# A change to a kernel

A Trainium2 kernel in raw Bass. Each change is traced through the code before it is run; then its result is given, and at the end why.

## The inputs

From the reference program:

~~~python
D_MODEL = 1024
BATCH = 1
SEQ = 1024
DEPTH = 2
GRID_W = 64
CTX_LEN = 256
N_EVEN = (DEPTH + 1) // 2
N_ODD = DEPTH // 2
EPS = 1e-6
CHUNK = 128
A_WIDTH = D_MODEL // 2
A_GROUPS = 4
A_GROUP_W = A_WIDTH // A_GROUPS
B_WIDTH = D_MODEL // 2
B_CH = 16
B_GROUPS = B_WIDTH // B_CH
B_STATE = 64
EVEN_IN = 3 * A_WIDTH + 2 * B_WIDTH
EVEN_MIX = A_WIDTH + B_WIDTH
HEAD_DIM = 128
N_Q = D_MODEL // HEAD_DIM
N_KV = 2
Q_PER_KV = N_Q // N_KV
C_WIDTH = N_Q * HEAD_DIM
KV_WIDTH = N_KV * HEAD_DIM
ODD_IN = 2 * C_WIDTH + 2 * KV_WIDTH
Q_BLOCK = 128
ROPE_THETA = 10000.0
ROPE_PAIRS = HEAD_DIM // 4
kernel_name = "hybrid_gmlp_s5_gqa_prefix_trunk"
~~~

The reference program's inputs, by name, type and shape:

~~~text
x: float32 [1, 1024, 1024]
c: float32 [1, 1024]
ctx: float32 [1, 256, 1024]
c_ctx: float32 [1024]
norm_g: float32 [2, 1024]
w_mod: float32 [2, 1024, 3072]
b_mod: float32 [2, 3072]
we_in: float32 [1, 1024, 2560]
we_out: float32 [1, 1024, 1024]
gm_v_g: float32 [1, 512]
gm_w_s: float32 [1, 4, 128, 128]
gm_b_s: float32 [1, 4, 128]
s5_lam_re: float32 [1, 2, 32, 64]
s5_lam_im: float32 [1, 2, 32, 64]
s5_log_dt: float32 [1, 2, 32]
s5_b_re: float32 [1, 2, 32, 64, 16]
s5_b_im: float32 [1, 2, 32, 64, 16]
s5_c_re: float32 [1, 2, 32, 16, 64]
s5_c_im: float32 [1, 2, 32, 16, 64]
s5_d: float32 [1, 512]
s5_w_glu: float32 [1, 512, 512]
s5_b_glu: float32 [1, 512]
wo_in: float32 [1, 1024, 2560]
wo_out: float32 [1, 1024, 1024]
q_norm_g: float32 [1, 128]
k_norm_g: float32 [1, 128]
final_g: float32 [1024]
~~~

## The kernel

This version passes the check below. Parts that the changes do not touch are left out, as marked.

~~~python
import math
from contextlib import ExitStack
import numpy as np
from concourse import mybir
F32 = mybir.dt.float32
F32R = mybir.dt.float32r
I32 = mybir.dt.int32
ACT = mybir.ActivationFunctionType
ALU = mybir.AluOpType
AX = mybir.AxisListType
P = 128
D = 1024
KT = D // P
NCTX, SEQ = 256, 1024
TOK = NCTX + SEQ
CT, LT = NCTX // P, SEQ // P
TT = CT + LT
EPS = 1e-6
# ... lines 19 to 21 left out
G = 32
HC = 16
NS = 64
# ... lines 25 to 30 left out
SLOT = 4096
NSLOT = 3
QC = 256
# ... lines 34 to 42 stand in the diff
            return es.enter_context(nc.sbuf_tensor(name, [P, n], dt))
        def sem(name):
            return es.enter_context(nc.semaphore(name))
        bop_d = nc.dram_tensor("bop_scratch", (2, P, 2, 16, P), F32, kind="Internal").ap()
        ct_d = nc.dram_tensor("cop_t_scratch", (4, P, 3, 8, P), F32, kind="Internal").ap()
        gate_d = nc.dram_tensor("gate_scratch", (LT, NKV, P, HPK, P), F32, kind="Internal").ap()
        x1_d = nc.dram_tensor("x1_scratch", (SEQ, D), F32, kind="Internal").ap()
        def region(name, n, *layouts):
            got = []
            for i, parts in enumerate(layouts):
# ... lines 53 to 65 left out
        RC, c_lo, Vh, ot_hi_c = region("region_c", 10240, [("c_lo", 0, 10240)], [("v_hi", 0, 2560), ("ot_hi_c", 6144, 3072)])
# ... lines 67 to 70 left out
        shared = sb("shared", 3072)
        ident = sb("ident", P)
        small = sb("small", 336)
        L8 = sb("lam8", P)
        rt = sb("rec_tmp", P)
        ps = es.enter_context(nc.psum_tensor("ps", [P, 8, 512], F32))
# ... lines 77 to 85 left out
        NCOL = 84
        colv = sm(NCOL)
# ... lines 88 to 96 left out
        epsc, onec = sm(1), sm(1)
# ... lines 98 to 114 left out
        Kraw = RB[:, 0:2560].rearrange("p (t f) -> p t f", f=256)
        gst = RB[:, 0:1024].rearrange("p (a n) -> p a n", a=2)
# ... lines 117 to 126 stand in the diff
        Yl = RC[:, 0:4096].rearrange("p (g s c) -> p g s c", s=CH, c=HC)
        Yc = RC[:, 4096:8192].rearrange("p (g s c) -> p g s c", s=CH, c=HC)
        hperm = RC[:, 8192:10240].rearrange("p (k t) -> p k t", t=NCTX)
        mixT = RC[:, :].rearrange("p (k t) -> p k t", t=TOK)
        qTh, qTl = (q.rearrange("p (i h q) -> p i h q", i=2, q=P) for q in (qTh, qTl))
        nm = nm.rearrange("p (i n) -> p i n", i=2)
        PF = [RC[:, a:a + 512] for a in (2560, 9216, 9728)] + [gst[:, 0], gst[:, 1]]
        Vl, Vh = (q.rearrange("p (t f) -> p t f", f=256) for q in (Vl, Vh))
        psum_p = RC[:, 3072:4096].rearrange("p (i n) -> p i n", i=2)
        GR = RC[:, 4096:4608]
        gbuf = RC[:, 5120:6144].rearrange("p (i n) -> p i n", i=2)
        OTh = [(ot_hi_a[:, D * t:D * t + D] if t < 5 else ot_hi_c[:, D * (t - 5):D * (t - 4)]).rearrange("p (h q) -> p h q", q=P)
               for t in range(LT)]
        fjunk = RC[:, 0:1024]
        zt = RA[:, 5120:7168].rearrange("p (a n) -> p a n", a=8)
        braw = RD[:, 0:1024].rearrange("p (r g h) -> p r g h", r=2, h=HC)
        cltmp = RD[:, 0:576].rearrange("p (g k o) -> p g k o", g=4, o=HC)
        BB = RD[:, 1024:2048].rearrange("p (r g h) -> p r g h", r=2, h=HC)
        Cx = RD[:, 2048:3072].rearrange("p (r g h) -> p r g h", r=2, h=HC)
# ... lines 146 to 161 left out
        shc = cutter(shared, 3072)
        lamr, lami, ldt = shc(G), shc(G), shc(G)
        s5t = [shc(G) for _ in range(24)]
        ki, kj = shc(G).bitcast(I32), shc(G).bitcast(I32)
        LP = shc(9 * 64).rearrange("p (k r g) -> p k r g", r=2, g=G)
        LPc = shc(9 * 64).rearrange("p (k r g) -> p k r g", r=2, g=G)
        LPb = shc(8 * 64).rearrange("p (k r g) -> p k r g", r=2, g=G)
        gtb = shared[:, 0:2048].rearrange("p (c f) -> p c f", c=2)
        wsT = shared[:, 2048:2560].rearrange("p (g q) -> p g q", g=4)
        bsb = shared[:, 2560:3072]
        fgb = shared[:, 1024:2048]
        qjunk = shared[:, 2304:2560]
        qss, qms, qrs = (shared[:, 2048 + 84 * i:2132 + 84 * i] for i in range(3))
        s_ld_const, s_ld_par, s_ld_b, s_ld_v, s_ld_ws, s_ld_bs = (
# ... lines 176 to 193 stand in the diff
            sem("vn_ok"), sem("vg_ok"), sem("bl_ok"), sem("bl_tr"), sem("bl_ev"), sem("cl_ok"))
        s_cop_out, s_k_mm, s_k_ev, s_t_in, s_t_out, s_par_dead = (
            sem("cop_out"), sem("k_mm"), sem("k_ev"), sem("t_in"), sem("t_out"), sem("par_dead"))
        s_hperm_ok, s_xs_mm, s_xs_eva, s_xs_evd, s_ws_tr, s_ws_ev = (
            sem("hperm_ok"), sem("xs_mm"), sem("xs_eva"), sem("xs_evd"), sem("ws_tr"), sem("ws_ev"))
        s_u_tr, s_u_ev, s_b_mm, s_b_evf, s_b_evb, s_gt_tr = (
            sem("u_tr"), sem("u_ev"), sem("b_mm"), sem("b_evf"), sem("b_evb"), sem("gt_tr"))
        s_gt_ev, s_rec, s_rec_ok, s_f_mm, s_f_ev, s_ga_ok = (
            sem("gt_ev"), sem("rec"), sem("rec_ok"), sem("f_mm"), sem("f_ev"), sem("ga_ok"))
        s_gm_mm, s_gm_ok, s_hn_f, s_hn_b, s_c_mm, s_c_ev = (
            sem("gm_mm"), sem("gm_ok"), sem("hn_f"), sem("hn_b"), sem("c_mm"), sem("c_ev"))
        s_y1_tr, s_y1_eva, s_y1_evd, s_y2_tr, s_y2_eva, s_y2_evd = (
            sem("y1_tr"), sem("y1_eva"), sem("y1_evd"), sem("y2_tr"), sem("y2_eva"), sem("y2_evd"))
        s_glu_mm, s_glu_sg, s_glu_ok, s_o_mm, s_o_t = (
            sem("glu_mm"), sem("glu_sg"), sem("glu_ok"), sem("o_mm"), sem("o_t"))
        s_o_ok, s_kv_mm, s_kv_ev, s_q_mm, s_q_ev, s_g_mm = (
            sem("o_ok"), sem("kv_mm"), sem("kv_ev"), sem("q_mm"), sem("q_ev"), sem("g_mm"))
        s_g_ev, s_k_ok, s_q_ok, s_kt_tr, s_kt_hi, s_kt_lo = (
            sem("g_ev"), sem("k_ok"), sem("q_ok"), sem("kt_tr"), sem("kt_hi"), sem("kt_lo"))
        s_hd_sq, s_hd_rt, s_ones = (
            sem("hd_sq"), sem("hd_rt"), sem("ones"))
        s_a_qT, s_a_qh, s_a_ql, s_a_mx, s_a_max, s_a_nt, s_a_nm = (
            sem("a_qT"), sem("a_qh"), sem("a_ql"), sem("a_mx"), sem("a_max"), sem("a_nt"), sem("a_nm"))
        s_a_ri, s_a_rt = sem("a_ri"), sem("a_rt")
        s_v_hi, s_v_lo, s_a_ph, s_a_pld, s_a_plp = (
            sem("v_hi"), sem("v_lo"), sem("a_ph"), sem("a_pld"), sem("a_plp"))
        s_a_s, s_a_p, s_a_sum, s_a_sm, s_a_gr, s_a_pv, s_a_o = (
            sem("a_s"), sem("a_p"), sem("a_sum"), sem("a_sm"), sem("a_gr"), sem("a_pv"), sem("a_o"))
        s_z_mm, s_z_t, s_z_ok, s_fin_sq, s_fin_rt, s_fin_g = (
            sem("z_mm"), sem("z_t"), sem("z_ok"), sem("fin_sq"), sem("fin_rt"), sem("fin_g"))
        s_bop_out = [sem(f"bop_out{i}") for i in range(2)]
        ld_x = [sem(f"ld_x{i}") for i in range(5)]
        w_in = [sem(f"w_in{i}") for i in range(NSLOT)]
        M = [("mod0", b) for b in range(6)] + [("mod1", b) for b in range(6)]
# ... lines 228 to 233 left out
        uses = [u for u, _ in early] + late
        slots = [i for _, i in early] + [2 - i % NSLOT for i in range(len(late))]
        place = {u: (slots[i], slots[:i].count(slots[i])) for i, u in enumerate(uses)}
        before = {u: ([None] + [w for w in uses[:i] if place[w][0] == place[u][0]])[-1] for i, u in enumerate(uses)}
        done_when = {M[m]: (s_mod_tr, m + 1) for m in range(12)}
        done_when |= {("v", 0): (s_v_mm, TT), ("xs", 0): (s_xs_mm, CH + 2), ("u", 0): (s_f_mm, 12), ("ga", 0): (s_f_mm, 24),
                      ("gb", 0): (s_f_mm, 36), ("glu", 0): (s_glu_mm, 12)}
        done_when |= {("bop", b): (s_b_mm, 16 * (b + 1)) for b in range(2)}
# ... lines 242 to 245 left out
        source = {"v": (we_in, W), "xs": (we_in, 3 * W), "u": (we_in, 0), "ga": (we_in, 2 * W), "gb": (we_in, 4 * W),
                  "mod0": (w_mod[0:1], 0), "mod1": (w_mod[1:2], 0), "out0": (we_out, 0), "out1": (wo_out, 0),
                  "kv": (wo_in, D), "q": (wo_in, 0), "gate": (wo_in, D + 512)}
# ... lines 249 to 253 left out
        def slot_raw(u):
            return slot(u)[:, 0:SLOT // 2].rearrange("p (k n) -> p k n", n=QC)
# ... lines 256 to 265 stand in the diff
            return (s_a_plp, n) if m % TT in on_pool else (s_a_pld, m + 1 - n)
        block = es.enter_context(nc.Block())
        @block.sync
        def _(sp):
            def ring_load(kind, b):
                u = (kind, b)
                if before[u]:
                    sp.wait_ge(*done_when[before[u]])
                dst = slot(u)
                if kind == "bop":
                    if b == 0:
                        sp.wait_ge(s_bop_out[0], 16 * 8)
                        sp.wait_ge(s_bop_out[1], 16 * 8)
                    src = bop_d[b].rearrange("p r g m -> p (r g m)")
                elif kind == "ct":
                    if b == 0:
                        sp.wait_ge(s_cop_out, 16 * 16)
                        sp.wait_ge(s_t_out, 16 * 4)
                    dst, src = dst[:, 0:3072], ct_d[b].rearrange("p r g m -> p (r g m)")
                elif kind == "glu":
                    dst = dst[:, 0:2048].rearrange("p (k n) -> p k n", n=512)
                    src = s5_w_glu[0].rearrange("(k p) n -> p k n", p=P)
                elif u in splits:
                    wt, a = source[kind]
                    dst = slot_raw(u)
                    src = wt[0][:, a + QC * b:a + QC * b + QC].rearrange("(k p) n -> p k n", p=P)
                else:
                    wt, a = source[kind]
                    dst = dst.rearrange("p (k n) -> p k n", n=512)
                    src = wt[0][:, a + 512 * b:a + 512 * b + 512].rearrange("(k p) n -> p k n", p=P)
                sp.dma_start(dst, src).then_inc(w_in[place[u][0]], 16)
            def token_loads(dst, name):
                sp.dma_start(dst[:, 0:CT, :], ctx_in[0].rearrange("(t p) f -> p t f", p=P)).then_inc(name[0], 16)
# ... lines 299 to 313 stand in the diff
            sp.wait_ge(s_h_tr, 24)
            sp.dma_start(dskip[0:HC].rearrange("p g h -> p (g h)"), s5_d.broadcast_to([HC, W])).then_inc(s_ld_ws, 16)
            sp.dma_start(wsraw, gm_w_s[0].rearrange("g p q -> p g q")).then_inc(s_ld_ws, 16)
            def cop_out(half):
                sp.wait_ge(s_cl_ok, half + 1)
                for q in range(2):
                    for r in range(2):
                        for d in range(2):
                            rows, k0 = slice(d * NS, (d + 1) * NS), 1 - d
                            sp.dma_start(ct_d[2 * half + q, rows, r].rearrange("p g (s o) -> p g s o", o=HC),
                                         CL[rows, r, 8 * q:8 * q + 8, k0:k0 + CH, :]).then_inc(s_cop_out, 16)
            def t_in(half):
                sp.wait_ge(s_k_ev, 4 * (half + 1))
                gs = slice(16 * half, 16 * half + 16)
                for s in range(CH):
                    rows = slice(HC * s, HC * s + HC)
                    sp.dma_start(Tsb[rows, gs, HC * s:P].rearrange("p g (k o) -> p g k o", o=HC),
                                 Kt[0:HC, :, 0:CH - s, :]).then_inc(s_t_in, 16)
                    if s:
                        sp.dma_start(Tsb[rows, gs, 0:HC * s].rearrange("p g (k o) -> p g k o", o=HC),
                                     Kt[32:32 + HC, :, 7 - s:7, :]).then_inc(s_t_in, 16)
            def t_out(half):
                sp.wait_ge(s_t_in, 16 * 15 * (half + 1))
                for q in range(2):
# ... lines 338 to 359 stand in the diff
            sp.dma_start(bsb, gm_b_s[0].rearrange("g (o q) -> o (g q)", o=1).broadcast_to([P, 512])).then_inc(s_ld_bs, 16)
            for u in uses[uses.index(("u", 0)):uses.index(("out0", 1)) + 1]:
                ring_load(*u)
            sp.wait_ge(s_y2_tr, 12)
            token_loads(x1, ld_x)
            ring_load("out0", 2)
# ... lines 366 to 368 left out
            sp.dma_start(L8[:], q_norm_g.broadcast_to([P, HD])).then_inc(s_ld_gain, 16)
            sp.dma_start(rt[:], k_norm_g.broadcast_to([P, HD])).then_inc(s_ld_gain, 16)
            ring_load("out0", 3)
            ring_load("kv", 0)
            ring_load("kv", 1)
# ... lines 374 to 379 left out
            for j in range(2 * NH):
                h, half = divmod(j, 2)
                sp.wait_ge(s_g_ev, j + 1)
                sp.dma_start(gate_d[4 * half:4 * half + 4, h // HPK, :, h % HPK, :].rearrange("b p q -> p b q"),
                             gst[:, half].rearrange("p (b q) -> p b q", q=P)).then_inc(s_gate_out[half], 16)
                if j % 4 == 3:
                    ring_load(*uses[uses.index(("gate", 3)) + j // 4])
            for half in range(2):
                sp.wait_ge(s_gate_out[half], 16 * NH)
            for i in range(2 * LT):
# ... lines 390 to 392 left out
                if i == 0:
                    sp.wait_ge(s_q_ok, 4 * LT)
                    sp.wait_ge(s_gt_ev, 6)
                    sp.dma_start(fgb, final_g.rearrange("(o f) -> o f", o=1).broadcast_to([P, D])).then_inc(s_ld_fin, 16)
# ... lines 397 to 406 left out
        def _(pool):
            g = nc.gpsimd
            n = [0]
            def step(ins):
                n[0] += 1
                ins.then_inc(s_pchain, 1)
                pool.wait_ge(s_pchain, n[0])
            pool.wait_ge(s_rs0, 1)
            for t in range(1, TT, 2):
                g.tensor_scalar(X[:, t], X[:, t], rstd[:, t:t + 1], None, ALU.mult).then_inc(s_xnp, 1)
            pool.wait_ge(s_par_ok, 1)
# ... lines 418 to 501 left out
        @block.scalar
        def _(act):
# ... lines 504 to 521 stand in the diff
                a.activation(junk, Xt, ACT.Square, accum_out=ssq[:, t:t + 1]).then_inc(done, 1)
            def weights_round(u):
                act.wait_ge(w_in[place[u][0]], 16 * (place[u][1] + 1))
                copy(slot_parts(u)[0], slot_raw(u)).then_inc(s_w_hi, 1)
            def mod_row(m):
                act.wait_ge(s_mod_mm, m + 1)
                copy(slot(M[m])[0:2, 0:512], ps[0:2, 6, :]).then_inc(s_mod_row, 1)
            def bop_evac(j):
# ... lines 530 to 532 left out
                copy(bstage[:, j % 2], ps[:, j % 4, :]).then_inc(s_bl_ev, 1)
            def between_tiles(work):
                for kind, i in work:
                    if kind == "rows":
                        mod_row(i)
# ... lines 538 to 544 stand in the diff
                squares(X[:, t], RB[:, 0:D], t, s_sq)
                if t == 5:
                    mod_row(0)
            act.wait_ge(s_sq, TT)
            a.activation(rstd, ssq, ACT.Sqrt, bias=epsc, scale=1.0 / D).then_inc(s_rt0, 1)
            mod_row(1)
            act.wait_ge(s_rs0, 1)
            for t in range(0, TT, 2):
                a.activation(X[:, t], X[:, t], ACT.Copy, scale=rstd[:, t:t + 1]).then_inc(s_xna, 1)
            for q, (t0, nt) in enumerate(CHUNKS):
                for k in range(KT):
                    j = KT * q + k
                    act.wait_ge(s_h_tr, j + 1)
                    copy(hT0[:, k, t0:t0 + nt], ps[:, j % 4, 0:nt]).then_inc(s_h_ev, 1)
                if q < 2:
                    mod_row(q + 2)
            act.wait_ge(s_mod_ok, 1)
            act.wait_ge(s_h_ev, 24)
            for q, (t0, nt) in enumerate(CHUNKS):
# ... lines 564 to 567 left out
            for t in range(TT):
                act.wait_ge(s_v_mm, t + 1)
                copy(vt[:, t], ps[:, 4 + t % 2, :]).then_inc(s_v_ev, 1)
                between_tiles(after_v.get(t, ()))
            act.wait_ge(s_h_evd, 12)
            act.wait_ge(s_bop_out[0], 16 * 8)
            act.wait_ge(s_bop_out[1], 16 * 8)
            copy(hperm.rearrange("p k (s n) -> p k s n", s=CH),
                 hT0[:, :, 0:NCTX].rearrange("p k (n s) -> p k s n", s=CH)).then_inc(s_hperm_ok, 1)
# ... lines 577 to 586 stand in the diff
                m = min(3, G - 3 * j)
                act.wait_ge(s_u_tr, j + 1)
                copy(U[:, 3 * j:3 * j + m, :].rearrange("p g n -> p (g n)"), ps[:, j % 4, 0:m * NCH]).then_inc(s_u_ev, 1)
# ... lines 590 to 592 left out
            for j in range(32):
                q, r = divmod(j, 2)
                act.wait_ge(s_b_mm, j + 1)
                copy(H[0:NS, 1:NCH + 1, r, 2 * q:2 * q + 2].rearrange("p n g -> p g n"),
                     ps[0:NS, j % 4, 0:2 * NCH].rearrange("p (g n) -> p g n", n=NCH)).then_inc(s_b_evf, 1)
# ... lines 598 to 601 left out
            for part in range(3):
                for fb in range(FB):
                    for q, (t0, nt) in enumerate(CHUNKS):
# ... lines 605 to 611 left out
            for r in range(2):
                mod_row(10 + r)
                copy(Hn[0:NS, r], H[0:NS, 0:NCH, r, :].rearrange("p n g -> p g n")).then_inc(s_hn_f, 1)
# ... lines 615 to 652 left out
            def x1_norms(q, tiles):
                act.wait_ge(s_rs0, q + 1)
                for t in tiles:
                    if t == 3:
                        act.wait_ge(s_x1[0], 16)
                    a.activation(xn[t], x1[:, t], ACT.Copy, scale=rstd[:, t:t + 1]).then_inc(s_xna, 1)
            for q, (t0, nt) in enumerate(CHUNKS):
# ... lines 660 to 663 left out
                cols = slice(t0 // P, (t0 + nt) // P)
                a.activation(rstd[:, cols], ssq[:, cols], ACT.Sqrt, bias=epsc, scale=1.0 / D).then_inc(s_rt1, 1)
# ... lines 666 to 676 left out
            def head_root(c0, n, seen):
                act.wait_ge(s_hd_sq, seen)
                a.activation(qrs[:, c0:c0 + n], qss[:, c0:c0 + n], ACT.Sqrt, bias=epsc, scale=1.0 / HD).then_inc(s_hd_rt, 1)
# ... lines 680 to 727 left out
            for m in range(TT * 2 * LT):
# ... lines 729 to 734 left out
                if m == 3:
                    for half in range(2):
                        act.wait_ge(s_gate_out[half], 16 * NH)
# ... lines 738 to 749 left out
            for t in range(LT):
# ... lines 751 to 753 left out
                a.activation(rstd[:, t:t + 1], ssq[:, t:t + 1], ACT.Sqrt, bias=epsc, scale=1.0 / D).then_inc(s_fin_rt, 1)
        @block.vector
        def _(dve):
            v = nc.vector
            n = [0]
            def step(ins):
                n[0] += 1
                ins.then_inc(s_chain, 1)
                dve.wait_ge(s_chain, n[0])
            def tt(o, a, b, op):
                step(v.tensor_tensor(o, a, b, op))
            def ts(o, a, s1, op1, s2=None, op2=ALU.bypass):
                step(v.tensor_scalar(o, a, s1, s2, op1, op2))
            def cp(o, a):
                step(v.tensor_copy(o, a))
            def refined(ss, m, rr):
                step(v.reciprocal(rr, rr))
                tt(ss, rr, rr, ALU.mult)
                tt(ss, ss, m, ALU.mult)
                ts(ss, ss, -0.5, ALU.mult, 1.5, ALU.add)
                tt(rr, rr, ss, ALU.mult)
            def row_rstd(c):
                ts(msq[:, c], ssq[:, c], 1.0 / D, ALU.mult, EPS, ALU.add)
# ... lines 777 to 791 stand in the diff
                ts(t4, xin, -87.0, ALU.max, 88.0, ALU.min)
                ts(ki, t4, 1.0 / math.log(2.0), ALU.mult)
                cp(kf, ki)
# ... lines 795 to 803 left out
                cp(ki, kf)
# ... lines 805 to 807 left out
            exp_(dt, ldt)
            tt(xe, lamr, dt, ALU.mult)
            exp_(mg, xe)
            tt(th, lami, dt, ALU.mult)
            ts(ki, th, 2.0 / math.pi, ALU.mult)
            cp(kf, ki)
            cp(rr, th)
# ... lines 815 to 818 left out
            ts(s_, r2, 1.0 / 362880, ALU.mult, -1.0 / 5040, ALU.add)
            for q in (1.0 / 120, -1.0 / 6, 1.0):
# ... lines 821 to 826 stand in the diff
                ts(c_, c_, q, ALU.add)
            ts(kj, ki, 1, ALU.bitwise_and)
            cp(odd, kj)
# ... lines 830 to 836 left out
            for o, add in ((sn, 0.0), (cn, 1.0)):
                ts(kf, kf, add, ALU.add)
                cp(ki, kf)
                ts(kj, ki, 1, ALU.logical_shift_right, 1, ALU.bitwise_and)
                cp(sg, kj)
                ts(sg, sg, -2.0, ALU.mult, 1.0, ALU.add)
# ... lines 843 to 851 stand in the diff
            step(v.reciprocal(den, den))
            ts(t3, lr, -1.0, ALU.add)
            tt(t1, t3, lamr, ALU.mult)
            tt(t2, li, lami, ALU.mult)
            tt(t1, t1, t2, ALU.add)
            tt(fr, t1, den, ALU.mult)
            tt(t1, li, lamr, ALU.mult)
            tt(t2, t3, lami, ALU.mult)
            tt(t1, t1, t2, ALU.subtract)
            tt(fi, t1, den, ALU.mult)
            step(v.memset(LP[:, 0, 0], 1.0))
            step(v.memset(LP[:, 0, 1], 0.0))
            cp(LP[:, 1, 0], lr)
            cp(LP[:, 1, 1], li)
            for m in (1, 2, 4):
                A = [LP[:, 1:m + 1, r] for r in range(2)]
                M = [LP[:, m, r].unsqueeze(1).broadcast_to([P, m, G]) for r in range(2)]
                O = [LP[:, m + 1:2 * m + 1, r] for r in range(2)]
                tmp = ctmp[:, 0:m * G].rearrange("p (m g) -> p m g", g=G)
                tt(O[0], A[0], M[0], ALU.mult)
                tt(tmp, A[1], M[1], ALU.mult)
                tt(O[0], O[0], tmp, ALU.subtract)
                tt(O[1], A[0], M[1], ALU.mult)
                tt(tmp, A[1], M[0], ALU.mult)
                tt(O[1], O[1], tmp, ALU.add)
            fwd, bwd = slice(0, NS), slice(NS, P)
            cp(LPc[fwd], LP[fwd])
            cp(LPc[bwd], LP[bwd, ::-1])
            cp(LPb[fwd], LP[fwd, 7::-1])
            cp(LPb[bwd], LP[bwd, 0:8])
            cp(L8[:, 0:32], LP[:, 8, 0])
# ... lines 883 to 889 stand in the diff
            tt(tmp, braw[:, 1], F[1], ALU.mult)
            tt(BB[:, 0], BB[:, 0], tmp, ALU.subtract)
# ... lines 892 to 901 stand in the diff
                v.tensor_tensor(modc[l][:, b0:b1], ps[:, 7, 64 * l + 2 * b0:64 * l + 2 * b1].rearrange("p (b c) -> p b c", c=2),
                                bmod[l][:, b0:b1].unsqueeze(2).broadcast_to([P, b1 - b0, 2]), ALU.add).then_inc(s_mod_ev, 1)
                dve.wait_ge(s_mod_ev, {4: 1, 6: 2, 10: 3, 12: 4}[k])
            def make_a(l):
                ts(hA[l], modc[l][:, 8:16], 1.0, ALU.add)
                v.tensor_tensor(hA[l], hA[l], ng[l].unsqueeze(2).broadcast_to([P, KT, 2]), ALU.mult).then_inc(s_mod_ok, 1)
                dve.wait_ge(s_mod_ok, l + 1)
            mod_evac(0, 4, 0, 16)
            make_a(0)
            dve.wait_ge(s_h_ev, 24)
            for q, (t0, nt) in enumerate(CHUNKS):
# ... lines 913 to 916 left out
            def build_cl(half):
                if half:
# ... lines 919 to 933 left out
                dve.wait_ge(s_cl_ok, half + 1)
            def k_evac(half):
                dve.wait_ge(s_ld_ws, 16 * 2)
                if half:
                    dve.wait_ge(s_t_in, 16 * 15)
                for q in range(4):
                    dve.wait_ge(s_k_mm, 4 * half + q + 1)
                    g4 = slice(4 * q, 4 * q + 4)
                    a4 = slice(16 * half + 4 * q, 16 * half + 4 * q + 4)
                    bk = ps[:, q, :].rearrange("p (g k o) -> p g k o", k=CH, o=HC)
                    cp(Kt[32:32 + HC, g4, 0:7], bk[32:32 + HC, :, 0:7])
                    cp(Kt[0:HC, g4], bk[0:HC])
                    tt(ddtmp[0:HC], ident[0:HC, 0:HC].unsqueeze(1).broadcast_to([HC, 4, HC]), dskip[0:HC, a4, :], ALU.mult)
                    v.tensor_tensor(Kt[0:HC, g4, 0], Kt[0:HC, g4, 0], ddtmp[0:HC], ALU.add).then_inc(s_k_ev, 1)
                    dve.wait_ge(s_k_ev, 4 * half + q + 1)
# ... lines 949 to 966 stand in the diff
                for q in range(4):
                    v.tensor_copy(Yc[0:CCH, :, 4 * j + q, :],
                                  ps[32 * q:32 * q + 32, 4 + j, :].rearrange("p (g c) -> p g c", c=HC)).then_inc(s_xs_evd, 1)
            mod_evac(1, 10, 0, 16)
# ... lines 971 to 1007 left out
            for r in range(2):
                v.tensor_copy(Hn[NS:P, r, :, 0:CCH], H[NS:P, CCH - 1::-1, r, :].rearrange("p n g -> p g n")).then_inc(s_hn_b, 1)
                v.tensor_copy(Hn[NS:P, r, :, CCH:NCH], H[NS:P, NCH - 1:CCH - 1:-1, r, :].rearrange("p n g -> p g n")).then_inc(s_hn_b, 1)
# ... lines 1011 to 1038 left out
            def x1_rstd(c):
                row_rstd(c)
                v.tensor_copy(small[:, 299:300], small[:, 0:1]).then_inc(s_rs0, 1)
# ... lines 1042 to 1095 left out
            def head_rstd(b, c0, n):
                cols = slice(c0, c0 + n)
# ... lines 1098 to 1108 left out
            for j in range(4 * LT):
# ... lines 1110 to 1117 left out
                if j == LT - 1:
                    for k in range(6):
# ... lines 1120 to 1122 left out
                        cols = slice(512 * q_, 512 * q_ + nt)
# ... lines 1124 to 1185 left out
            for j in range(4 * LT + 1):
# ... lines 1187 to 1192 left out
                if j > 3 * LT:
                    t = j - 3 * LT - 1
                    dve.wait_ge(s_fin_rt, t + 1)
                    row_rstd(slice(t, t + 1))
# ... lines 1197 to 1199 left out
        def _(pe):
# ... lines 1201 to 1203 left out
                pe.wait_ge(w_in[place[u][0]], 16 * (place[u][1] + 1))
                return u
# ... lines 1206 to 1222 stand in the diff
                    pe.wait_ge(s_mod_row, m)
                for k in range(KT):
                    last = te.matmul(ps[0:2, 6, :], cond[:, k], slot_kn(u)[:, k], start=k == 0, stop=k == KT - 1)
                last.then_inc(s_mod_mm, 1)
            def mod_cols(m):
                l, b = divmod(m, 6)
                pe.wait_ge(s_mod_row, m + 1)
                if m in (4, 6, 10):
                    pe.wait_ge(s_mod_ev, {4: 1, 6: 2, 10: 3}[m])
                for f in range(4):
                    o = 64 * l + 2 * (4 * b + f)
# ... lines 1234 to 1240 stand in the diff
                    j = KT * q + k
                    if j >= 4:
                        readers(j - 4)
                    for t in range(nt // P):
                        if k == 0:
                            pe.wait_ge(*x_ok(t0 // P + t))
                        last = tr(ps[:, j % 4, t * P:t * P + P], Xr[t0 // P + t][:, P * k:P * k + P])
                    last.then_inc(tr_done, 1)
            def h0_readers(j):
                pe.wait_ge(s_h_ev, j + 1)
            def x0_ok(t):
                return (s_xnp, (t + 1) // 2) if t % 2 else (s_xna, t // 2 + 1)
            def x1_ok(t):
                if t >= 3 and t % 2:
                    return s_xna, TT // 2 + (t - 1) // 2
# ... lines 1256 to 1266 left out
            pe.wait_ge(s_h_ev, 24)
            def token_major(u, bank, lhs, signal):
                for k in range(KT):
                    last = te.matmul(ps[:, bank, :], lhs(k), slot_kn(u)[:, k], start=k == 0, stop=k == KT - 1)
                last.then_inc(signal, 1)
            def lags(half):
                pe.wait_ge(s_cl_ok, half + 1)
                if half:
                    pe.wait_ge(s_k_ev, 4)
                    pe.wait_ge(s_bl_ev, 16)
                for q in range(4):
                    for m in range(4):
                        gl, g = 4 * q + m, 16 * half + 4 * q + m
                        base = P * m
                        for r in range(2):
                            te.matmul(ps[0:HC, q, base:base + HC], BB[:, r, g], Cx[:, r, g], start=r == 0, stop=r == 1)
                        for d in range(2):
                            rows, o = slice(d * NS, (d + 1) * NS), base + (HC if d == 0 else 0)
                            for r in range(2):
                                last = te.matmul(ps[32 * d:32 * d + HC, q, o:o + 7 * HC], BB[rows, r, g],
                                                 CL[rows, r, gl, 1:8].rearrange("p k o -> p (k o)"), start=r == 0, stop=r == 1)
                    last.then_inc(s_k_mm, 1)
            def bop_transposes(j):
                q, r = divmod(j, 2)
                pe.wait_ge(s_bl_ok, q // 2 + 1)
                if j >= 4:
                    pe.wait_ge(s_bl_ev, j - 3)
                else:
                    pe.wait_ge(s_k_ev, j + 1)
                for m in range(4):
                    last = tr(ps[:, j % 4, P * m:P * m + P], BL[:, r, 4 * q + m].rearrange("p s h -> p (s h)"))
                last.then_inc(s_bl_tr, 1)
            def between_tiles(work):
                for kind, i in work:
                    if kind == "rows":
                        mod_rows(i)
                    if kind == "cols":
                        mod_cols(i)
                    if kind == "lags":
                        lags(i)
# ... lines 1307 to 1313 stand in the diff
                    pe.wait_ge(s_h_eva, {0: 4, 2: 8, 6: 12}[t])
                    pe.wait_ge(s_h_evd, {0: 4, 2: 8, 6: 12}[t])
# ... lines 1316 to 1318 left out
                between_tiles(after_v.get(t, ()))
            u = arrived("xs", 0)
            pe.wait_ge(s_v_ev, TT)
            for s in range(CH):
                if s >= 2:
                    pe.wait_ge(s_xs_eva, s - 1)
                token_major(u, 4 + s % 2, lambda k: hT0[:, k, NCTX + s:TOK:CH], s_xs_mm)
                between_tiles(after_xs.get(s, ()))
            pe.wait_ge(s_hperm_ok, 1)
# ... lines 1328 to 1333 stand in the diff
                last = tr(ps[:, 5, P * g:P * g + P], wsraw[:, g])
            last.then_inc(s_ws_tr, 1)
            pe.wait_ge(s_k_ev, 8)
            for j in range(11):
                if j >= 4:
                    pe.wait_ge(s_u_ev, j - 3)
                for m in range(min(3, G - 3 * j)):
                    g = 3 * j + m
                    tr(ps[:, j % 4, NCH * m:NCH * m + CCH], Yc[0:CCH, g].rearrange("p s c -> p (s c)"))
                    last = tr(ps[:, j % 4, NCH * m + CCH:NCH * (m + 1)], Yl[:, g].rearrange("p s c -> p (s c)"))
                last.then_inc(s_u_tr, 1)
            pe.wait_ge(s_u_ev, 11)
            for j in range(32):
                q, r = divmod(j, 2)
                u = arrived("bop", q // 8)
# ... lines 1349 to 1363 left out
            pe.wait_ge(s_mod_ev, 3)
# ... lines 1365 to 1396 left out
            pe.wait_ge(s_mod_ev, 4)
# ... lines 1398 to 1409 left out
            pe.wait_ge(s_mod_ok, 2)
# ... lines 1411 to 1529 left out
            def max_rows(i):
                pe.wait_ge(s_a_max, HPK * (i + 1))
                tr(ps[0:HPK, 2, 256:256 + P], smax[:, i % 2]).then_inc(s_a_nt, 1)
# ... lines 1533 to 1572 left out
            for j in range(2 * NH):
                h, half = divmod(j, 2)
# ... lines 1575 to 1578 left out
                fs, cols = slice(P * (h % 2), P * (h % 2) + P), slice(NCTX + 512 * half, NCTX + 512 * half + 512)
# ... lines 1580 to 1623 left out
_ROPE = (np.arange(SEQ)[:, None] // 64, np.arange(SEQ)[:, None] % 64)
def kernel(**inputs):
# ... lines 1626 to 1629 left out
    def declare(name, a):
        arrays[name] = a
        args.append(nc.dram_tensor(name, a.shape, mybir.dt.from_np(a.dtype), kind="ExternalInput").ap())
# ... lines 1633 to 1640 stand in the diff
    declare("rope_cos", np.cos(ang).astype(np.float32))
    declare("rope_sin", np.sin(ang).astype(np.float32))
    out = nc.dram_tensor("out", (1, SEQ, D), F32, kind="ExternalOutput").ap()
    build(nc, *args, out)
    r = run_bass_kernel_spmd(nc, [arrays], core_ids=[0])
    return r.results[0]["out"]
~~~

## The check

Each version is built for the chip and then run in the instruction-level simulator with its race detector on. The run must end, and the outputs must be finite and agree with the reference within bounds. A version can fail by a data race, a semaphore race, a deadlock, NaN or inf, wrong values, a read of memory that it has not written, or a refusal by the build. The simulator fills memory that was never written with NaN and refuses most reads of bytes that still belong to an earlier tile.

## Change 1, to the kernel above

~~~diff
--- before.py
+++ after.py
@@ -34,9 +34,8 @@
 CHUNKS = [(0, 256), (256, 512), (768, 512)]
 LN2_HI, LN2_LO = 0.693359375, -2.12194440e-4
 PIO2 = (1.5703125, 4.83751296997e-4, 7.54978995489e-8)
-def build(nc, x, c, ctx_in, c_ctx, norm_g, w_mod, b_mod, we_in, we_out, gm_v_g, gm_w_s, gm_b_s,
-          s5_lam_re, s5_lam_im, s5_log_dt, s5_b_re, s5_b_im, s5_c_re, s5_c_im, s5_d,
-          s5_w_glu, s5_b_glu, wo_in, wo_out, q_norm_g, k_norm_g, final_g,
+def build(nc, x, ctx_in, cols_in, w_mod, we_in, we_out, gm_v_g, gm_w_s, gm_b_s,
+          lam_in, s5_log_dt, b_in, c_in, s5_d, s5_w_glu, wo_in, wo_out, q_norm_g, k_norm_g, final_g,
           ident_in, cos_in, sin_in, out):
     with ExitStack() as es:
         def sb(name, n, dt=F32):
@@ -117,10 +116,6 @@
         ones = RB[:, 1024:1152]
         Vt = RB[:, 2560:5120].rearrange("p (t f) -> p t f", f=256)
         KTh, KTl = (q.rearrange("p (j t) -> p j t", t=TOK) for q in (KTh, KTl))
-        lraw = RC[:, 0:384].rearrange("p (a m) -> p a m", a=3)
-        ldraw = RC[:, 384:386]
-        colrow = RC[:, 1536:1664]
-        craw = RC[:, 512:1536].rearrange("p (r q m) -> p r q m", r=2, m=P)
         BL = RC[:, 0:8192].rearrange("p (r g s h) -> p r g s h", r=2, g=G, h=HC)
         btmp = RC[:, 8192:9216].rearrange("p (g s h) -> p g s h", g=8, h=HC)
         bstage = RC[:, 9216:10240].rearrange("p (a m) -> p a m", a=2)
@@ -176,18 +171,18 @@
             sem("ld_const"), sem("ld_par"), sem("ld_b"), sem("ld_v"), sem("ld_ws"), sem("ld_bs"))
         s_ld_tab, s_ld_gain, s_ld_fin, s_stored, s_w_hi, s_w_lo = (
             sem("ld_tab"), sem("ld_gain"), sem("ld_fin"), sem("stored"), sem("w_hi"), sem("w_lo"))
-        s_mod_row, s_mod_tr, s_lam_ok, s_mod_ev, s_rt0, s_rs0, s_xna, s_xnp, s_h_ev = (
-            sem("mod_row"), sem("mod_tr"), sem("lam_ok"), sem("mod_ev"), sem("rt0"), sem("rs0"), sem("xna"), sem("xnp"), sem("h_ev"))
+        s_mod_row, s_mod_tr, s_mod_ev, s_rt0, s_rs0, s_xna, s_xnp, s_h_ev = (
+            sem("mod_row"), sem("mod_tr"), sem("mod_ev"), sem("rt0"), sem("rs0"), sem("xna"), sem("xnp"), sem("h_ev"))
         s_x1 = [sem(f"x1_{i}") for i in range(4)]
         s_gate_out, s_gate_in = ([sem(f"{n}{i}") for i in range(2)] for n in ("gate_out", "gate_in"))
         s_mix_hi, s_mix_lo, s_sq1, s_rt1, s_xn1, s_h1_tr = (
             sem("mix_hi"), sem("mix_lo"), sem("sq1"), sem("rt1"), sem("xn1"), sem("h1_tr"))
         s_h1_hi, s_h1_t, s_h1_lo, s_a_oh, s_a_ol = (
             sem("h1_hi"), sem("h1_t"), sem("h1_lo"), sem("a_oh"), sem("a_ol"))
-        s_chain, s_pchain, s_lraw_ok, s_par_tr, s_par_ok, s_cond_ok = (
-            sem("chain"), sem("pchain"), sem("lraw_ok"), sem("par_tr"), sem("par_ok"), sem("cond_ok"))
-        s_col_ok, s_mod_mm, s_mod_ok, s_sq, s_rt_req, s_rt_ok = (
-            sem("col_ok"), sem("mod_mm"), sem("mod_ok"), sem("sq"), sem("rt_req"), sem("rt_ok"))
+        s_chain, s_pchain, s_par_ok, s_cond_ok = (
+            sem("chain"), sem("pchain"), sem("par_ok"), sem("cond_ok"))
+        s_mod_mm, s_mod_ok, s_sq, s_rt_req, s_rt_ok = (
+            sem("mod_mm"), sem("mod_ok"), sem("sq"), sem("rt_req"), sem("rt_ok"))
         s_h_tr, s_h_eva, s_h_evd, s_v_mm, s_v_ev = (
             sem("h_tr"), sem("h_eva"), sem("h_evd"), sem("v_mm"), sem("v_ev"))
         s_vn_ok, s_vg_ok, s_bl_ok, s_bl_tr, s_bl_ev, s_cl_ok = (
@@ -256,10 +251,11 @@
         def slot_parts(u):
             i = place[u][0]
             return [q.rearrange("p (k n) -> p k n", n=QC) for q in (w_split[2 * i + 1], w_split[2 * i])]
-        after_v = {2: [("lags", 0)], 4: [("bop", 0)], 5: [("bop", 4)], 6: [("bop", 8)],
-                   7: [("bop", 12), ("rows", 4)], 8: [("cols", 4), ("lags", 1)]}
-        after_xs = {0: [("rows", 5)], 1: [("cols", 5), ("rows", 6)], 2: [("cols", 6)], 3: [("rows", 7)],
-                    4: [("cols", 7), ("rows", 8)], 5: [("cols", 8)], 6: [("rows", 9)], 7: [("cols", 9)]}
+        after_v = {4: [("rows", 4)], 5: [("cols", 4)], 8: [("lags", 0)]}
+        after_xs = {0: [("rows", 5)], 1: [("cols", 5), ("bop", 0)], 2: [("bop", 4)], 3: [("bop", 8)],
+                    4: [("bop", 12), ("rows", 6)], 5: [("cols", 6), ("rows", 7)], 6: [("cols", 7), ("rows", 8)],
+                    7: [("cols", 8), ("lags", 1)]}
+        after_ctx = [("rows", 9), ("cols", 9)]
         on_pool = (1, 3, 5)
         def p_rest_done(m):
             n = len(on_pool) * (m // TT) + sum(t <= m % TT for t in on_pool)
@@ -299,15 +295,11 @@
                 for t in range(0, LT, 2):
                     sp.dma_start(dst[:, CT + t:CT + t + 2, :],
                                  x[0, t * P:(t + 2) * P, :].rearrange("(t p) f -> p t f", p=P)).then_inc(name[1 + t // 2], 16)
-            sp.dma_start(ident[:], ident_in).then_inc(s_ld_const, 16)
-            r0 = 0
-            for rows in (c[0], c_ctx, b_mod[0], b_mod[1], norm_g[0], norm_g[1], s5_b_glu[0]):
-                rows = rows.rearrange("(k p) -> k p", p=P)
-                sp.dma_start(colrow[r0:r0 + rows.shape[0]], rows).then_inc(s_ld_const, 16)
-                r0 += rows.shape[0]
+            sp.dma_start(colv, cols_in).then_inc(s_ld_const, 16)
             ring_load(*M[0])
             token_loads(X, ld_x)
-            for u in uses[1:6]:
+            sp.dma_start(ident[:], ident_in).then_inc(s_ld_const, 16)
+            for u in uses[1:7]:
                 ring_load(*u)
             sp.wait_ge(s_par_ok, 1)
             sp.dma_start(vgb, gm_v_g.broadcast_to([P, W])).then_inc(s_ld_v, 16)
@@ -338,22 +330,21 @@
                     a = 16 * half + 8 * q
                     sp.dma_start(ct_d[2 * half + q, :, 2], Tsb[:, a:a + 8, :]).then_inc(s_t_out, 16)
             cop_out(0)
+            ring_load(*M[5])
+            ring_load(*M[6])
             t_in(0)
             t_out(0)
-            ring_load(*M[4])
+            ring_load(*M[7])
             for j in range(16):
                 q, r = divmod(j, 2)
                 sp.wait_ge(s_bl_ev, j + 1)
                 sp.dma_start(bop_d[q // 4, :, r, 4 * (q % 4):4 * (q % 4) + 4, :],
                              bstage[:, j % 2].rearrange("p (g m) -> p g m", m=P)).then_inc(s_bop_out[j % 2], 16)
+            ring_load(*M[8])
             cop_out(1)
-            ring_load(*M[5])
+            ring_load(*M[9])
             t_in(1)
             t_out(1)
-            ring_load(*M[6])
-            ring_load(*M[7])
-            ring_load(*M[8])
-            ring_load(*M[9])
             ring_load("bop", 0)
             ring_load("bop", 1)
             sp.wait_ge(s_par_dead, 1)
@@ -504,18 +495,11 @@
             a = nc.scalar
             def copy(o, i):
                 return a.activation(o, i, ACT.Copy)
-            for k, tensor in enumerate((s5_lam_re, s5_lam_im)):
-                act.dma_start(lraw[0:G, k].rearrange("g (d p) -> g d p", d=2),
-                              tensor[0].rearrange("d g p -> g d p")).then_inc(s_ld_par, 16)
-            act.dma_start(ldraw[0:G], s5_log_dt[0].rearrange("d g -> g d"), allow_slow_non_contiguous=True).then_inc(s_ld_par, 16)
-            for r, tensor in enumerate((s5_c_re, s5_c_im)):
-                for d in range(2):
-                    act.dma_start(craw[:, r, :, d * NS:(d + 1) * NS],
-                                  tensor[0, d].rearrange("(q g) h p -> (g h) q p", q=4)).then_inc(s_ld_par, 16)
-            for r, tensor in enumerate((s5_b_re, s5_b_im)):
-                for d in range(2):
-                    act.dma_start(braw[d * NS:(d + 1) * NS, r],
-                                  tensor[0, d].rearrange("g p h -> p g h")).then_inc(s_ld_b, 16)
+            act.dma_start(shared[:, 0:2 * G], lam_in).then_inc(s_ld_par, 16)
+            for d in range(2):
+                act.dma_start(ldt[d * NS:(d + 1) * NS], s5_log_dt[0, d:d + 1].broadcast_to([NS, G])).then_inc(s_ld_par, 16)
+            act.dma_start(braw.rearrange("p r g h -> p (r g h)"), b_in).then_inc(s_ld_b, 16)
+            act.dma_start(Cx.rearrange("p r g h -> p (r g h)"), c_in).then_inc(s_ld_b, 16)
             def squares(Xt, junk, t, done):
                 if t:
                     act.wait_ge(done, t)
@@ -538,7 +522,7 @@
                     if kind == "bop":
                         for j in range(i, i + 4):
                             bop_evac(j)
-            act.wait_ge(s_col_ok, 1)
+            act.wait_ge(s_ld_const, 16)
             a.activation(cond, cond, ACT.Silu).then_inc(s_cond_ok, 1)
             for t in range(TT):
                 act.wait_ge(ld_x[t // 2], 16)
@@ -577,10 +561,11 @@
             for s in range(CH):
                 act.wait_ge(s_xs_mm, s + 1)
                 copy(Yl[:, :, s, :], ps[:, 4 + s % 2, :].rearrange("p (g c) -> p g c", c=HC)).then_inc(s_xs_eva, 1)
-                if s == 5:
+                if s == 7:
                     act.wait_ge(s_rt_req, 1)
                     a.activation(rstd, msq, ACT.Sqrt).then_inc(s_rt_ok, 1)
                 between_tiles(after_xs.get(s, ()))
+            between_tiles(after_ctx)
             act.wait_ge(s_t_out, 16 * 4)
             act.wait_ge(s_ws_ev, 1)
             for j in range(11):
@@ -777,15 +762,7 @@
                 refined(ssq[:, c], msq[:, c], rstd[:, c])
             step(v.memset(epsc, EPS))
             step(v.memset(onec, 1.0))
-            dve.wait_ge(s_par_tr, 1)
-            v.tensor_copy(colv, ps[:, 6, 0:NCOL]).then_inc(s_col_ok, 1)
-            dve.wait_ge(s_ld_par, 16 * 7)
-            v.tensor_copy(lraw[0:G, 2].rearrange("g (d p) -> g d p", d=2),
-                          ldraw[0:G].unsqueeze(2).broadcast_to([G, 2, NS])).then_inc(s_lraw_ok, 1)
-            dve.wait_ge(s_par_tr, 2)
-            for k, dst in enumerate((lamr, lami, ldt)):
-                v.tensor_copy(dst, ps[:, 7, 32 * k:32 * k + 32]).then_inc(s_lam_ok, 1)
-            dve.wait_ge(s_lam_ok, 3)
+            dve.wait_ge(s_ld_par, 16 * 3)
             (dt, xe, kf, rr, ex, mg, s_, c_, r2, odd, sg, sn, cn, lr, li, fr, fi, t1, t2, t3, den, msk, t4, th) = s5t
             def exp_(o, xin):
                 ts(msk, xin, -87.0, ALU.is_ge)
@@ -821,6 +798,9 @@
                 tt(s_, s_, r2, ALU.mult)
                 ts(s_, s_, q, ALU.add)
             tt(s_, s_, rr, ALU.mult)
+            dve.wait_ge(s_rt0, 1)
+            row_rstd(slice(0, TT))
+            v.tensor_copy(small[:, 335:336], small[:, 334:335]).then_inc(s_rs0, 1)
             ts(c_, r2, -1.0 / 3628800, ALU.mult, 1.0 / 40320, ALU.add)
             for q in (-1.0 / 720, 1.0 / 24, -0.5, 1.0):
                 tt(c_, c_, r2, ALU.mult)
@@ -843,9 +823,6 @@
                 tt(o, o, sg, ALU.mult)
             tt(lr, mg, cn, ALU.mult)
             tt(li, mg, sn, ALU.mult)
-            dve.wait_ge(s_rt0, 1)
-            row_rstd(slice(0, TT))
-            v.tensor_copy(small[:, 335:336], small[:, 0:1]).then_inc(s_rs0, 1)
             tt(den, lamr, lamr, ALU.mult)
             tt(t1, lami, lami, ALU.mult)
             tt(den, den, t1, ALU.add)
@@ -883,7 +860,7 @@
             cp(L8[:, 32:64], LP[:, 8, 0])
             cp(L8[:, 64:96], LP[:, 8, 1])
             ts(L8[:, 96:128], LP[:, 8, 1], -1.0, ALU.mult)
-            dve.wait_ge(s_ld_b, 16 * 4)
+            dve.wait_ge(s_ld_b, 16 * 2)
             F = [q.unsqueeze(2).broadcast_to([P, G, HC]) for q in (fr, fi)]
             tmp = ctmp.rearrange("p (g h) -> p g h", h=HC)
             tt(BB[:, 0], braw[:, 0], F[0], ALU.mult)
@@ -892,10 +869,7 @@
             tt(BB[:, 1], braw[:, 1], F[0], ALU.mult)
             tt(tmp, braw[:, 0], F[1], ALU.mult)
             tt(BB[:, 1], BB[:, 1], tmp, ALU.add)
-            dve.wait_ge(s_par_tr, 4)
-            cp(Cx[:, 0], ps[:, 4, :].rearrange("p (g h) -> p g h", h=HC))
-            v.tensor_scalar(Cx[:, 1], ps[:, 5, :].rearrange("p (g h) -> p g h", h=HC), -1.0, None,
-                            ALU.mult).then_inc(s_par_ok, 1)
+            v.tensor_scalar(Cx[:, 1], Cx[:, 1], -1.0, None, ALU.mult).then_inc(s_par_ok, 1)
             dve.wait_ge(s_par_ok, 1)
             def mod_evac(l, k, b0, b1):
                 dve.wait_ge(s_mod_tr, k)
@@ -949,18 +923,18 @@
             build_cl(0)
             k_evac(0)
             build_cl(1)
-            k_evac(1)
+            mod_evac(0, 6, 16, 24)
             for t in range(TT):
                 dve.wait_ge(s_v_ev, t + 1)
                 step(v.bn_stats(bnst, vt[:, t]))
                 step(v.bn_aggr(mv[:, t], bnst))
-            mod_evac(0, 6, 16, 24)
             ts(msq.unsqueeze(2), mv[:, :, 1:2], EPS, ALU.add)
             v.tensor_copy(ssq, msq).then_inc(s_rt_req, 1)
             dve.wait_ge(s_rt_ok, 1)
             refined(ssq, msq, rstd)
             for t in range(TT):
                 v.tensor_scalar(vt[:, t], vt[:, t], mv[:, t, 0:1], rstd[:, t:t + 1], ALU.subtract, ALU.mult).then_inc(s_vn_ok, 1)
+            k_evac(1)
             dve.wait_ge(s_bl_tr, 16)
             for j in range(2):
                 dve.wait_ge(s_xs_mm, CH + j + 1)
@@ -1206,17 +1180,7 @@
             def tr(o, i):
                 m = i.shape[0]
                 return te.transpose(o, i, ident[0:m, 0:m])
-            pe.wait_ge(s_ld_const, 16 * 8)
-            tr(ps[:, 6, 0:NCOL], colrow[0:NCOL]).then_inc(s_par_tr, 1)
-            pe.wait_ge(s_ld_par, 16 * 7)
-            pe.wait_ge(s_lraw_ok, 1)
-            for k in range(3):
-                last = tr(ps[:, 7, 32 * k:32 * k + 32], lraw[0:G, k])
-            last.then_inc(s_par_tr, 1)
-            for r in range(2):
-                for q in range(4):
-                    last = tr(ps[:, 4 + r, P * q:P * q + P], craw[:, r, q])
-                last.then_inc(s_par_tr, 1)
+            pe.wait_ge(s_ld_const, 16 * 2)
             def mod_rows(m):
                 u = arrived(*M[m])
                 if m:
@@ -1234,7 +1198,6 @@
                     last = tr(ps[:, 7, o:o + 2], slot(M[m])[0:2, P * f:P * f + P])
                 last.then_inc(s_mod_tr, 1)
             pe.wait_ge(s_cond_ok, 1)
-            pe.wait_ge(s_lam_ok, 3)
             def to_features(q, Xr, x_ok, tr_done, readers):
                 t0, nt = CHUNKS[q]
                 for k in range(KT):
@@ -1307,7 +1270,6 @@
                     if kind == "bop":
                         for j in range(i, i + 4):
                             bop_transposes(j)
-            pe.wait_ge(s_par_ok, 1)
             u = arrived("v", 0)
             for t in range(TT):
                 if t in (0, 2, 6):
@@ -1328,6 +1290,7 @@
             for j in range(2):
                 pe.wait_ge(s_xs_eva, 7 + j)
                 token_major(u, 4 + j, lambda k: hperm[:, k, P * j:P * j + P], s_xs_mm)
+            between_tiles(after_ctx)
             pe.wait_ge(s_xs_evd, 8)
             pe.wait_ge(s_ld_ws, 32)
             for g in range(4):
@@ -1633,8 +1596,15 @@
     names = ["x", "c", "ctx", "c_ctx", "norm_g", "w_mod", "b_mod", "we_in", "we_out", "gm_v_g", "gm_w_s", "gm_b_s",
              "s5_lam_re", "s5_lam_im", "s5_log_dt", "s5_b_re", "s5_b_im", "s5_c_re", "s5_c_im", "s5_d",
              "s5_w_glu", "s5_b_glu", "wo_in", "wo_out", "q_norm_g", "k_norm_g", "final_g"]
-    for name in names:
-        declare(f"in_{name}", np.ascontiguousarray(inputs[name]))
+    laid = {name: inputs[name] for name in names}
+    rows = [inputs[name].reshape(-1, P) for name in ("c", "c_ctx", "b_mod", "norm_g", "s5_b_glu")]
+    laid["cols"] = np.concatenate(rows).T
+    laid["lam"] = np.stack([inputs[name][0].transpose(0, 2, 1).reshape(P, G) for name in ("s5_lam_re", "s5_lam_im")], 1).reshape(P, 2 * G)
+    laid["s5_b"] = np.stack([inputs[name][0].transpose(0, 2, 1, 3).reshape(P, G * HC) for name in ("s5_b_re", "s5_b_im")], 1).reshape(P, -1)
+    laid["s5_c"] = np.stack([inputs[name][0].transpose(0, 3, 1, 2).reshape(P, G * HC) for name in ("s5_c_re", "s5_c_im")], 1).reshape(P, -1)
+    for name in ("x", "ctx", "cols", "w_mod", "we_in", "we_out", "gm_v_g", "gm_w_s", "gm_b_s", "lam", "s5_log_dt", "s5_b", "s5_c",
+                 "s5_d", "s5_w_glu", "wo_in", "wo_out", "q_norm_g", "k_norm_g", "final_g"):
+        declare(f"in_{name}", np.ascontiguousarray(laid[name]))
     freqs = 10000.0 ** (-np.arange(HD // 4, dtype=np.float32) / np.float32(HD // 4))
     ang = np.concatenate([(p.astype(np.float32) * freqs).astype(np.float32) for p in _ROPE], axis=1)
     declare("identity", np.eye(P, dtype=np.float32))
~~~

### Trace

1. Hunks in order.
- Signature: raw parameter tensors replaced by `cols_in`, `lam_in`, `b_in`, `c_in`.
- Views `lraw`, `ldraw`, `colrow`, `craw` in `RC` dropped. `BL`, `btmp`, `bstage` stay.
- Semaphores `s_lam_ok`, `s_lraw_ok`, `s_par_tr`, `s_col_ok` dropped.
- `after_v` and `after_xs` rebuilt, `after_ctx` added. All four `bop` groups move from the v tiles to the xs tiles.
- SP: `colv` direct, `ident` after the tokens, `uses[1:7]`, and M[5] to M[9] reordered.
- ACT: four kinds of parameter load into `shared`, `ldt`, `braw`, `Cx`. Silu now waits on `s_ld_const`. The `rstd` root moves to s == 7, and `after_ctx` is called.
- DVE: parameter waits, `row_rstd` moved earlier, `Cx[:,1]` negated in place, `mod_evac(0,6)` and `k_evac(1)` moved.
- PE: parameter transposes and three waits removed, `after_ctx` added.
- Host: arrays laid out in numpy.

2. Host shapes. `cols` rows: c 8, c_ctx 8, b_mod 2*3072/128 = 48, norm_g 16, s5_b_glu 512/128 = 4. The sum is 84 = `NCOL`, in the old row order. `lam`: (2,32,64) transposed to (2,64,32) and reshaped to [128,32], twice, giving 64 columns for `shared[:, 0:2 * G]`. `lamr` and `lami` are the first two cuts of `shared`, so they match. `s5_b` is [128, 2*512], as is `braw`. `s5_c` goes (2,32,16,64) to (2,64,32,16), which gives partition (d,p) and free (g,h), matching the old transpose. The layouts agree.

3. `ldt`: two broadcasts, to partitions 0..63 and 64..127. `s_ld_par` gets 1 + 2 = 3 DMAs, and DVE waits for 48, the full total. `s_ld_b` gets 2, and DVE waits for 32. `Cx` is read only after that wait, so the in-place negation has its data. The SBUF operands `braw` (RD 0:1024) and `Cx` (RD 2048:3072) do not overlap.

4. `small[:, 334:335]` replaces `small[:, 0:1]` as the source of the dummy copy. The cuts of `small` are in left-out lines, so its writer is not seen. `row_rstd` moved into the sine work needs `s_rt0`, which ACT raises after squares and `mod_row(0)`, `mod_row` waits on PE, and PE needs `s_cond_ok` and M[0]. None of those depends on the DVE trigonometry, so this move introduces no cycle.

5. `s_ld_const` receives 16 from `colv` and 16 from `ident`, both issued by SP with no wait on the first in between. ACT now has `act.wait_ge(s_ld_const, 16)`. Can increments of the second load help meet it? The Trainium skill's DMA page says two DMAs in flight on one semaphore can let a count pass before the first has fully landed, and that completion is not FIFO per issuing engine. The value 16 may therefore mix both loads, and `cond` may be read early. This is a real but timing-dependent hazard: M[0] and five token DMAs lie between the two. PE's wait for 32 covers the full sum.

6. Ring loads. The old code used `uses[1:6]` and then M[4], so `uses[6]` should be M[4]. The list itself is left out. `rows 4` used to run after v tile 7, before `s_v_mm` reaches TT = 10, so M[4] did not wait for the v slot. If its predecessor is an earlier mod block, `s_mod_tr` reaches it before the v loop. M[5] waits after `cop_out(0)`. `cols 4` now runs after v tile 5, so even a wait for `s_mod_tr` 5 is met. That much closes.

7. V loop. PE at t = 4 runs `rows 4`, at t = 5 `cols 4`, at t = 8 `lags 0`. `lags(0)` waits `s_cl_ok` 1 from `build_cl(0)`. The removed `s_par_ok` wait on PE is covered for `BB` and `Cx`, because DVE raises `s_par_ok` before `build_cl(0)` in program order and waits for it. ACT's v loop runs `copy(vt...)`, `mod_row(4)` at t = 4, and nothing for `cols` or `lags`. It ends with t = 9.

8. What does ACT meet next? The printed, unchanged lines are `act.wait_ge(s_h_evd, 12)`, `act.wait_ge(s_bop_out[0], 16 * 8)`, `act.wait_ge(s_bop_out[1], 16 * 8)`, then `copy(hperm...)`. Only after them comes `for s in range(CH)` with `between_tiles(after_xs...)`.
Who raises `s_bop_out`? SP's loop over j in 0..15 does, and DMA j follows `sp.wait_ge(s_bl_ev, j + 1)`. `s_bl_ev` is raised by `bop_evac(j)`, which ACT's `between_tiles` calls for kind `bop`. In the old table those were at v tiles 4 to 7: 16 evacuations before the wait, 8 DMAs per parity, 128 each. In the new table `bop` entries sit only in `after_xs` at 1, 2, 3 and 4. At ACT's wait `s_bl_ev` is 0, so SP's j = 0 cannot issue and `s_bop_out` stays 0. The evacuations are later on the same in-order ACT stream.

9. Can any other engine break it? PE runs xs s = 0, then `rows 5`, then s = 1, then `cols 5`, which has `pe.wait_ge(s_mod_row, 6)`. `mod_row(5)` is in ACT's `after_xs[0]`, behind the stuck wait. PE stops there. DVE stops in `mod_evac(0, 6, 16, 24)` at `s_mod_tr` 6, which `cols 5` would raise. SP stops at or before `s_bl_ev` 1. The left-out ACT lines before the v loop cannot hold these evacuations: the old code made all 16 through the table, and the SP loop counts exactly 16. The cycle is closed.

10. A conflict that those waits guard: `BL` occupies RC 0:8192 and `Yl` is RC 0:4096. ACT's `Yl[:, :, 0, :]` copy would overwrite `BL[:, 0, :, 0, :]`, which `bop_transposes` now reads only after xs tile 1. With the old table every transpose preceded xs. Now what orders that `Yl` write after those reads is ACT's `s_bop_out` waits, and ACT never gets past them. The moves to s == 7 and `after_ctx` are likewise never reached.

11. Weighing. The shared count on `s_ld_const` (step 5) occurs earlier in time and would be a semaphore race if the detector objects to it, but it depends on completion timing. The `BL`/`Yl` overwrite lies beyond the stop. ACT's wait for `s_bop_out` 128, with the producing evacuations placed after it on ACT, fails on every schedule. The forecast is a deadlock, with the semaphore race as the main rival.

Verdict before the run: it deadlocks (chance of passing: 2 in 100).

### Result

The version failed with a semaphore race.

~~~text
SemaphoreRace: SP (I-59) increments semaphore 100:ld_const from 16 to 32 and is not ordered after Activation (I-1291)'s wait for it >= 16, which can be met by SP (I-52) (incremented it to 16) and also by this update: on hardware the wait may pass after either.
~~~

## Trying a fix

Step 5 found this: I-59 is the `ident` load, I-52 the `colv` load, I-1291 ACT's wait for 16. `colv` needs its own semaphore. Step 8's deadlock and step 10's overwrite need all `bop` work back before xs, with `k_evac(1)` and SP's loads ordered to suit.

~~~diff
--- before.py
+++ after.py
@@ -180,6 +180,6 @@
         s_h1_hi, s_h1_t, s_h1_lo, s_a_oh, s_a_ol = (
             sem("h1_hi"), sem("h1_t"), sem("h1_lo"), sem("a_oh"), sem("a_ol"))
-        s_chain, s_pchain, s_par_ok, s_cond_ok = (
-            sem("chain"), sem("pchain"), sem("par_ok"), sem("cond_ok"))
+        s_chain, s_pchain, s_par_ok, s_cond_ok, s_ld_cols = (
+            sem("chain"), sem("pchain"), sem("par_ok"), sem("cond_ok"), sem("ld_cols"))
         s_mod_mm, s_mod_ok, s_sq, s_rt_req, s_rt_ok = (
             sem("mod_mm"), sem("mod_ok"), sem("sq"), sem("rt_req"), sem("rt_ok"))
@@ -252,8 +252,8 @@
             i = place[u][0]
             return [q.rearrange("p (k n) -> p k n", n=QC) for q in (w_split[2 * i + 1], w_split[2 * i])]
-        after_v = {4: [("rows", 4)], 5: [("cols", 4)], 8: [("lags", 0)]}
-        after_xs = {0: [("rows", 5)], 1: [("cols", 5), ("bop", 0)], 2: [("bop", 4)], 3: [("bop", 8)],
-                    4: [("bop", 12), ("rows", 6)], 5: [("cols", 6), ("rows", 7)], 6: [("cols", 7), ("rows", 8)],
-                    7: [("cols", 8), ("lags", 1)]}
+        after_v = {2: [("lags", 0)], 4: [("rows", 4), ("bop", 0)], 5: [("cols", 4), ("bop", 4)],
+                   6: [("bop", 8)], 7: [("bop", 12)], 8: [("lags", 1)]}
+        after_xs = {0: [("rows", 5)], 1: [("cols", 5)], 4: [("rows", 6)], 5: [("cols", 6), ("rows", 7)],
+                    6: [("cols", 7), ("rows", 8)], 7: [("cols", 8)]}
         after_ctx = [("rows", 9), ("cols", 9)]
         on_pool = (1, 3, 5)
@@ -296,5 +296,5 @@
                     sp.dma_start(dst[:, CT + t:CT + t + 2, :],
                                  x[0, t * P:(t + 2) * P, :].rearrange("(t p) f -> p t f", p=P)).then_inc(name[1 + t // 2], 16)
-            sp.dma_start(colv, cols_in).then_inc(s_ld_const, 16)
+            sp.dma_start(colv, cols_in).then_inc(s_ld_cols, 16)
             ring_load(*M[0])
             token_loads(X, ld_x)
@@ -331,9 +331,6 @@
                     sp.dma_start(ct_d[2 * half + q, :, 2], Tsb[:, a:a + 8, :]).then_inc(s_t_out, 16)
             cop_out(0)
-            ring_load(*M[5])
-            ring_load(*M[6])
             t_in(0)
             t_out(0)
-            ring_load(*M[7])
             for j in range(16):
                 q, r = divmod(j, 2)
@@ -341,9 +338,12 @@
                 sp.dma_start(bop_d[q // 4, :, r, 4 * (q % 4):4 * (q % 4) + 4, :],
                              bstage[:, j % 2].rearrange("p (g m) -> p g m", m=P)).then_inc(s_bop_out[j % 2], 16)
-            ring_load(*M[8])
             cop_out(1)
-            ring_load(*M[9])
+            ring_load(*M[5])
             t_in(1)
             t_out(1)
+            ring_load(*M[6])
+            ring_load(*M[7])
+            ring_load(*M[8])
+            ring_load(*M[9])
             ring_load("bop", 0)
             ring_load("bop", 1)
@@ -523,5 +523,5 @@
                         for j in range(i, i + 4):
                             bop_evac(j)
-            act.wait_ge(s_ld_const, 16)
+            act.wait_ge(s_ld_cols, 16)
             a.activation(cond, cond, ACT.Silu).then_inc(s_cond_ok, 1)
             for t in range(TT):
@@ -924,4 +924,5 @@
             k_evac(0)
             build_cl(1)
+            k_evac(1)
             mod_evac(0, 6, 16, 24)
             for t in range(TT):
@@ -935,5 +936,4 @@
             for t in range(TT):
                 v.tensor_scalar(vt[:, t], vt[:, t], mv[:, t, 0:1], rstd[:, t:t + 1], ALU.subtract, ALU.mult).then_inc(s_vn_ok, 1)
-            k_evac(1)
             dve.wait_ge(s_bl_tr, 16)
             for j in range(2):
@@ -1181,5 +1181,5 @@
                 m = i.shape[0]
                 return te.transpose(o, i, ident[0:m, 0:m])
-            pe.wait_ge(s_ld_const, 16 * 2)
+            pe.wait_ge(s_ld_const, 16)
             def mod_rows(m):
                 u = arrived(*M[m])
~~~

Each constant load now has its own count, and PE gets `colv` ordered through `s_cond_ok`. All 16 evacuations precede ACT's `s_bop_out` waits and the `Yl` copies, and SP reaches its bop loop without waiting for M[5] to M[7]. `k_evac(1)` before `mod_evac` lets `t_in(1)` finish before M[6] is loaded. Remaining risks are the unseen writer of `small[:, 334:335]`, the left-out `uses` order, and memory shared by the newly direct loads. A pass is likelier than not. Chance of passing: 72 in 100.

The patched version failed with a data race.

~~~text
RaceCondition: Single-core race (core 0)
READ(small) without proper synchronization with prior op WRITE(small) which is DVE instruction #1, but this READ is only synchronized with DVE instructions through #0.
Prior Instruction I-3445 : DVE Memset out=[dt.float32@small_set+254:[[336, 128], [1, 1]]] mode=Const constant=897988541  update:S[chain]++1
Current Instruction I-1324 : ACT Activation wait:S[sq]>=10 out=[dt.float32@small_set+232:[[336, 128], [1, 10]]] in=[dt.float32@small_set+212:[[336, 128], [1, 10]], dt.float32@small_set+254:[[336, 128], [1, 1]], 0.0009765625, 0] func=ActivationFunctionType.Sqrt  update:S[rt0]++1
~~~

### A second try, on top of the first

The first fault no longer shows; a second, hidden one does. I-3445 is DVE's first memset, `epsc` at `small` offset 254. I-1324 is ACT's first Sqrt, whose bias reads it. Before the change ACT waited for `s_col_ok`, which DVE raised after both memsets; the change's direct `s_ld_const` wait dropped that order. ACT must wait for DVE. `s_chain` reaches 1 after `epsc` and 2 after `onec`; each later increment follows DVE's wait for the one before, so a wait for 2 is unambiguous and covers both constants. A related slip: before `s_rs0` the printed writers of `small` cover `colv`, statistics and constants, none shown reaching column 334, which the dummy copy reads. Column 334 is likely unwritten there, so its source becomes `onec`, which is certainly written.

~~~diff
--- before.py
+++ after.py
@@ -530,4 +530,5 @@
                 if t == 5:
                     mod_row(0)
+            act.wait_ge(s_chain, 2)
             act.wait_ge(s_sq, TT)
             a.activation(rstd, ssq, ACT.Sqrt, bias=epsc, scale=1.0 / D).then_inc(s_rt0, 1)
@@ -801,5 +802,5 @@
             dve.wait_ge(s_rt0, 1)
             row_rstd(slice(0, TT))
-            v.tensor_copy(small[:, 335:336], small[:, 334:335]).then_inc(s_rs0, 1)
+            v.tensor_copy(small[:, 335:336], onec).then_inc(s_rs0, 1)
             ts(c_, r2, -1.0 / 3628800, ALU.mult, 1.0 / 40320, ALU.add)
             for q in (-1.0 / 720, 1.0 / 24, -0.5, 1.0):
~~~

The wait for `s_chain` 2 orders ACT behind both memsets, and DVE performs them before any wait on ACT, so no cycle arises. The increments it does not count all follow the two it does. The copy now reads a column that its own engine wrote and waited for. What remains open is the restored schedule, which this run did not reach, and further orderings formerly carried by the removed parameter transposes. A pass is more likely than not. Chance of passing: 73 in 100.

The patched version passed the check.

The check confirms the separate count for `colv`, the `s_chain` order and the restored schedule together; the patched version was not run on a chip. Both reported faults are cured. Given up are the later `bop` and `lags` groups, `k_evac(1)` after the normalisation and the early M[5] to M[9] loads; the host layouts stay. No run tested those moves alone. The `onec` source ran only together with the new wait, and calling column 334 likely unwritten rests partly on left-out lines.

## Why change 1 failed

The first rule is the message's: a wait must not be reachable through an update that it does not count and that is ordered neither after the wait nor after the increments it counts. In the passing kernel eight loads shared `s_ld_const`, but its only printed waiter asked for all of them, `16 * 8`; ACT waited on `s_col_ok`.

The second rule concerns memory: a read on one engine needs a synchronised path from the write on another, and `s_col_ok` had carried that path as well.

A chip could be harmed by the first fault. The Trainium skill's DMA page says a DMA's engines count up separately, so `ident` increments can complete 16 while part of `colv` has not landed, and ACT reads stale `cond`. The 2 MiB M[0] load between them makes that rarer but gives no guarantee (not run).

The trace in hindsight. Step 5 found the right pair, but called it dependent on completion timing, and step 11 ranked it below the later stop. The check judges ordering, and ACT's wait comes long before the `s_bop_out` waits, so the missing order is met first.

Steps 8 and 9 still hold as reading: `bop` evacuations stand behind ACT's own wait. No run reached that stop. The patched version puts all four `bop` groups in `after_v`, which removes that cycle and also step 10's `BL`/`Yl` hazard.

Step 1 miscounted: the diff removes four PE waits, on `s_ld_par`, `s_lraw_ok`, `s_lam_ok` and `s_par_ok`, not three. No step visited what `act.wait_ge(s_col_ok, 1)` also protected: the write of `epsc` before ACT's Sqrt with `bias=epsc`. With PE's `s_lam_ok` wait gone too, no other printed path from DVE to ACT remained there. The second run confirmed the data race, and the patched version orders it through `s_chain`.

Step 4 left the writer of `small[:, 334:335]` open. The patched version avoids the question by copying `onec`, so no run settles it.

To carry over. When DMA loads that share a semaphore gain a waiter for less than their total, check whether every increment it does not count is ordered after that wait or after the increments it counts, and rank a miss by where the wait stands. When a wait is removed, list every earlier write of the signalling engine that it also ordered.
